# A change to a kernel

A Trainium2 kernel in Tile. Each change is traced through the code before it is run; then its result is given, and at the end why.

## The reference

~~~python
import numpy as np
def setup_inputs():
    batch, m, k, n = 16, 512, 512, 512
    return {
        "a": np.random.randn(batch, k, m).astype(np.float32),
        "b": np.random.randn(batch, k, n).astype(np.float32),
    }
def reference(a: np.ndarray, b: np.ndarray) -> np.ndarray:
    return np.matmul(a.transpose(0, 2, 1), b).astype(np.float32)
import numpy as _np_drawn
_drawn = setup_inputs
def setup_inputs():
    _np_drawn.random.seed(125490926)
    return _drawn()
~~~

## The kernel

This version passes the check below.

~~~python
from contextlib import ExitStack
import concourse.bass as bass
import concourse.tile as tile
from concourse import bass_utils, mybir
from concourse._compat import with_exitstack
@with_exitstack
def kernel_body(
    ctx: ExitStack,
    tc: tile.TileContext,
    a: bass.AP,
    b: bass.AP,
    out: bass.AP,
):
    nc = tc.nc
    P = 128
    batch, K, M = a.shape
    _, _, N = b.shape
    f32 = mybir.dt.float32
    bf = mybir.dt.bfloat16
    G = 2
    Q = P // G
    R = K // Q
    V = 2
    RV = R // V
    T = M // P
    H = T // 2
    pairs = batch // G
    in_v = [x.rearrange("(pair g) (q r) m -> pair (g q) r m", g=G, r=R) for x in (a, b)]
    in0_v = [x.rearrange("batch (p r) m -> batch p r m", r=RV) for x in (a, b)]
    top_v = [x[0][0:P].rearrange("p m -> p () m") for x in (a, b)]
    low_v = [x[0][P:K].rearrange("(p r) m -> p r m", r=RV - 1) for x in (a, b)]
    out_v = out.rearrange("(pair g) (c t) n -> pair c g t n", g=G, t=T)
    NX = 4
    NO = pairs - 1
    pool = ctx.enter_context(tc.tile_pool(name="sb", bufs=1))
    psum = ctx.enter_context(tc.tile_pool(name="ps", bufs=1, space=bass.MemoryType.PSUM))
    done = pool.tile([1, 96], f32, name="done")
    dve_done, act_done = done[:, 0:2 * pairs], done[:, 2 * pairs:3 * pairs]
    x_ts = [pool.tile([P, R, M], f32, name=f"x{j}") for j in range(NX)]
    abf_ts = [pool.tile([P, RV, M], bf, name=f"abf{v}") for v in range(V)]
    bbf_ts = [pool.tile([P, RV, N], bf, name=f"bbf{v}") for v in range(V)]
    o_ts = [pool.tile([P, G, T, N], f32, name=f"o{j}") for j in range(NO)]
    ps_ts = [[psum.tile([P, 2, N], f32, name=f"ps{g}{h}") for h in range(H)] for g in range(G)]
    s_x = [tc.alloc_semaphore(f"s_x{j}") for j in range(NX)]
    s_f = [tc.alloc_semaphore(f"s_f{j}") for j in range(2)]
    s_h = tc.alloc_semaphore("s_h")
    s_o0 = tc.alloc_semaphore("s_o0")
    s_o = tc.alloc_semaphore("s_o")
    s_in = tc.alloc_semaphore("s_in")
    s_cast = tc.alloc_semaphore("s_cast")
    s_v = tc.alloc_semaphore("s_v")
    s_mm = tc.alloc_semaphore("s_mm")
    s_ev = [tc.alloc_semaphore(f"s_ev{h}") for h in range(H)]
    s_out = tc.alloc_semaphore("s_out")
    with tc.tile_critical(no_gpsimd_drain=True):
        for j in range(2):
            nc.sync.dma_start(x_ts[j][:, 0:1, :], top_v[j]).then_inc(s_f[j], 16)
            nc.sync.dma_start(x_ts[j][:, 1:RV, :], low_v[j]).then_inc(s_f[j], 16)
        for j in range(2):
            nc.sync.dma_start(x_ts[j][:, RV:R, :], in0_v[j][1]).then_inc(s_x[j], 16)
        for n in range(2, 2 * pairs):
            if n >= NX:
                nc.sync.wait_ge(s_in, n - NX + 1)
            src, x = in_v[n % 2][n // 2], x_ts[n % NX]
            if n < 2 * pairs - 1:
                nc.sync.dma_start(x[:], src).then_inc(s_x[n % NX], 16)
            else:
                nc.sync.dma_start(x[:, 0:RV, :], src[:, 0:RV, :]).then_inc(s_h, 16)
                nc.sync.dma_start(x[:, RV:R, :], src[:, RV:R, :]).then_inc(s_x[n % NX], 16)
        nc.sync.wait_ge(s_h, 16)
        for i in range(pairs - 1):
            nc.sync.wait_ge(s_out, i + 1)
            nc.sync.dma_start(out_v[i], o_ts[i % NO][:]).then_inc(s_o if i else s_o0, 16)
        for u in range(G):
            if u:
                nc.vector.wait_ge(s_mm, H)
            for j, bf_ts in enumerate((abf_ts, bbf_ts)):
                nc.vector.wait_ge(s_x[j] if u else s_f[j], 16 if u else 32)
                nc.vector.tensor_copy(
                    out=bf_ts[0][:], in_=x_ts[j][:, u * RV:(u + 1) * RV, :]
                ).then_inc(s_cast, 1)
                if u == G - 1:
                    nc.vector.memset(dve_done[:, j:j + 1], 0.0).then_inc(s_in, 1)
        for i in range(1, pairs):
            for v in range(V):
                if i == 1 and v == 0:
                    nc.vector.wait_ge(s_mm, G * H)
                if i > 1 and v == 0:
                    nc.vector.wait_ge(s_v, G * (i - 1))
                if i > 1 and v == 1:
                    nc.vector.wait_ge(s_mm, G * H * i)
                for n in (2 * i, 2 * i + 1):
                    last = n == 2 * pairs - 1
                    if last and v == 0:
                        nc.vector.wait_ge(s_h, 16)
                    if last and v == 1 or not last and v == 0:
                        nc.vector.wait_ge(s_x[n % NX], 16 * (n // NX + 1))
                    nc.vector.tensor_copy(
                        out=(bbf_ts if n % 2 else abf_ts)[v][:],
                        in_=x_ts[n % NX][:, v * RV:(v + 1) * RV, :],
                    ).then_inc(s_cast, 1)
                    if v == V - 1:
                        nc.vector.memset(dve_done[:, n:n + 1], 0.0).then_inc(s_in, 1)
        for h in range(H):
            nc.tensor.sem_inc(s_ev[h], 1)
        with nc.tensor.Fori(0, G):
            a_m = abf_ts[0][:].rearrange("p r (c t) -> p r t c", t=T)
            nc.tensor.wait_ge(s_cast, 2).then_inc(s_cast, -2)
            for t in range(T):
                h = t // 2
                if t % 2 == 0:
                    nc.tensor.wait_ge(s_ev[h], 1).then_inc(s_ev[h], -1)
                for r in range(RV):
                    mm = nc.tensor.matmul(
                        ps_ts[0][h][:, t % 2, :],
                        a_m[:, r, t],
                        bbf_ts[0][:, r, :],
                        start=(r == 0),
                        stop=(r == RV - 1),
                    )
                if t % 2:
                    mm.then_inc(s_mm, 1)
        with nc.tensor.Fori(0, pairs - 1):
            for v in range(V):
                nc.tensor.wait_ge(s_cast, 2).then_inc(s_cast, -2)
                for t in range(T):
                    h = t // 2
                    if v == 0 and t % 2 == 0:
                        nc.tensor.wait_ge(s_ev[h], 1).then_inc(s_ev[h], -1)
                    for r in range(RV):
                        for g in range(G):
                            rows = slice(g * Q, (g + 1) * Q)
                            a_m = abf_ts[v][rows, r, :].rearrange("p (c t) -> p t c", t=T)
                            mm = nc.tensor.matmul(
                                ps_ts[g][h][:, t % 2, :],
                                a_m[:, t],
                                bbf_ts[v][rows, r, :],
                                start=(v == 0 and r == 0),
                                stop=(v == V - 1 and r == RV - 1),
                            )
                            if v == 0 and t == T - 1 and r == RV - 1:
                                mm.then_inc(s_v, 1)
                            if v == V - 1 and t % 2 and r == RV - 1:
                                mm.then_inc(s_mm, 1)
        for i in range(pairs):
            if i == NO:
                nc.scalar.wait_ge(s_o0, 16)
            if i == 0:
                for g in range(G):
                    for h in range(H):
                        nc.scalar.wait_ge(s_mm, H * g + h + 1)
                        nc.scalar.copy(
                            out=o_ts[0][:, g, 2 * h:2 * h + 2, :], in_=ps_ts[0][h][:]
                        ).then_inc(s_ev[h], 1)
            for h in range(H if i else 0):
                for g in range(G):
                    nc.scalar.wait_ge(s_mm, G * H * i + G * h + g + 1)
                    ev = nc.scalar.copy(
                        out=o_ts[i % NO][:, g, 2 * h:2 * h + 2, :], in_=ps_ts[g][h][:]
                    )
                ev.then_inc(s_ev[h], 1)
            nc.scalar.memzero(act_done[:, i:i + 1]).then_inc(s_out, 1)
    with tc.tile_critical(sync_engine=mybir.EngineType.Pool, no_gpsimd_drain=True):
        nc.gpsimd.wait_ge(s_o0, 16)
        nc.gpsimd.wait_ge(s_o, 16 * (pairs - 2))
    tc.no_sync_barrier()
    nc.sync.dma_start(out_v[pairs - 1], o_ts[(pairs - 1) % NO][:])
_INS = ['a', 'b']
_OUTS = [((16, 512, 512), 'float32')]
def kernel(**inputs):
    import numpy as _np
    import concourse.bacc as _bacc
    import concourse.tile as _tile
    from concourse import mybir as _mybir
    from concourse.bass_utils import run_bass_kernel_spmd as _run
    nc = _bacc.Bacc("TRN2", target_bir_lowering=False, num_devices=1)
    arrays, args = {}, []
    for name in _INS:
        a = _np.ascontiguousarray(inputs[name])
        if a.dtype.kind in "iu":
            a = a.astype(_np.int64)
        arrays[f"in_{name}_dram"] = a
        args.append(nc.dram_tensor(f"in_{name}_dram", a.shape, _mybir.dt.from_np(a.dtype), kind="ExternalInput").ap())
    for i, (shape, dtype) in enumerate(_OUTS):
        dt = _mybir.dt.from_np(_np.dtype(dtype))
        args.append(nc.dram_tensor(f"out_{i}_dram", shape, dt, kind="ExternalOutput").ap())
    with _tile.TileContext(nc) as tc:
        kernel_body(tc, *args)
    r = _run(nc, [arrays], core_ids=[0])
    got = tuple(r.results[0][f"out_{i}_dram"] for i in range(len(_OUTS)))
    return got[0]
~~~

## The check

Each version is built for the chip and then run in the instruction-level simulator with its race detector on. The run must end, and the outputs must be finite and agree with the reference within bounds. A version can fail by a data race, a semaphore race, a deadlock, NaN or inf, wrong values, a read of memory that it has not written, or a refusal by the build. The simulator fills memory that was never written with NaN and refuses most reads of bytes that still belong to an earlier tile. Tile gives a tile its slot at its first write; tiles of one tag take their slots in the order in which the code first writes them, while other ready work may be reordered; a deadlock over slots is found when the kernel is built. The race detector takes semaphore waits and drains, with what follows from them, as order. Queue order serves between TensorE's matmuls and transposes, except in the row-tile case below; on another engine it does not order a compute instruction's write after an earlier compute instruction's read, whatever the distance. It also counts as data races, when nothing orders them, two engines on one PSUM bank and 32-partition quadrant, reads included; two matmuls from different row tiles of one tiling mode into one bank and quadrant; and two Pool instructions in which different Q7 cores both read or both write the same 16 partitions, the cores being counted from each operand's start partition. A wait on an engine's compute instruction covers its earlier compute instructions. Most reads of SBUF or PSUM bytes last written under another tensor's name are refused, padding included.

## Change 1, to the kernel above

~~~diff
--- before.py
+++ after.py
@@ -55,6 +55,7 @@
     with tc.tile_critical(no_gpsimd_drain=True):
         for j in range(2):
             nc.sync.dma_start(x_ts[j][:, 0:1, :], top_v[j]).then_inc(s_f[j], 16)
+        for j in range(2):
             nc.sync.dma_start(x_ts[j][:, 1:RV, :], low_v[j]).then_inc(s_f[j], 16)
         for j in range(2):
             nc.sync.dma_start(x_ts[j][:, RV:R, :], in0_v[j][1]).then_inc(s_x[j], 16)
~~~

### Trace

1. The diff has one hunk, in the first critical section, on the sync queue. A second `for j in range(2):` splits the loop that issues the first loads. The issue order was top0, low0, top1, low1; it becomes top0, top1, low0, low1. Touched: `x_ts[0]`, `x_ts[1]` rows r = 0 and r = 1..RV-1, semaphores `s_f[0]` and `s_f[1]`. No shape, index, tag or count changes.

2. Constants. P = 128, K = 512, Q = 64, R = 8, V = 2, RV = 4, T = 4, H = 2, pairs = 8, NX = 4, NO = 7. `top_v[j]` is batch 0 rows 0..127 as [128, 1, 512]; `low_v[j]` is rows 128..511 as [128, 3, 512]. Destinations are `x[:, 0:1, :]` and `x[:, 1:4, :]`. They are disjoint in the free dimension, so no order between the two is needed. The low load's source and destination evaluate `j` from the new loop header, which sits directly above the `low_v[j]` line. Does the split leave `j` stale at 1 for the low loads? No: the added header rebinds it to 0 and 1, and the line keeps its inner indentation.

3. Semaphore totals. `s_f[0]` gets top0 and low0, 16 each, 32 in all; `s_f[1]` gets top1 and low1, 32. The only waits are on the vector queue at u = 0: `nc.vector.wait_ge(s_x[j] if u else s_f[j], 16 if u else 32)`. Two DMAs in flight share one semaphore; can the wait pass on a partial mix? The Trainium skill's DMA page states that an intermediate value does not tell which bytes landed, while each DMA adds its full 16 only on completion. Here 32 is the whole sum of all increments ever made to `s_f[j]`, so it can be met only when both have landed. Issue order is irrelevant to that.

4. Does interleaving put another semaphore's DMA between two of one semaphore's? Yes, top1 now goes between top0 and low0, but it counts on `s_f[1]`. No wait sits on the sync queue among these six loads, so nothing can block: the first sync wait is `nc.sync.wait_ge(s_in, n - NX + 1)` at n = 4.

5. Next loads: `x_ts[j][:, RV:R, :]` with `s_x[j]` += 16, rows 4..7, disjoint from rows 0..3. The vector wait at u = 1 is `s_x[j]` at 16. The next increment of `s_x[0]` is at n = 4, after `s_in` >= 1, which comes from a memset after the u = 1 cast of j = 0. So value 16 comes only from the first half load. At n = 4 the vector wait is 16*(4//4+1) = 32, matching.

6. Reuse of slot 0 at n = 4 overwrites rows 0..7. Are the u = 0 cast's reads covered? `s_in` is incremented by the memset following the u = 1 cast on the vector queue, and a wait on an engine's compute instruction covers its earlier compute instructions. Both casts of x0 precede it. For n = 5, `s_in` >= 2 comes after the u = 1 cast of x1. Unchanged by the hunk, and the new order of loads only precedes it.

7. First compute: casts at u = 0 add 2 to `s_cast`; TensorE waits 2 and subtracts 2. Cast row layout: batch 0's K rows are split as r = 0 -> row p, r = 1..3 -> row 128 + 3p + (r-1). A and b use the same mapping, so each contraction pairs equal k; all 512 rows are summed once. Values do not change.

8. Middle and last trips. n = 8 waits for `s_in` >= 5, n = 14 for 11, and n = 15 for 12 with the split on `s_h` and `s_x[3]`. `s_x[3]` gets n = 3, 7, 11, 15: 64, and the last wait is 16*(15//4+1) = 64. Output loads, `s_o0` 16 and `s_o` 96 = 16*(8-2), do not involve the changed lines.

9. Legality and space. No operand is new: the four DMAs carry the same fp32 source and destination as before, on SP with equal dtypes. No tile is added; x tiles are written under their own names before the casts read them. The first write of `x_ts[1]` now precedes the low write of `x_ts[0]`, but the order of first writes among tiles (x0, then x1) stays, and each has its own name and slot.

10. Weighing. The riskiest access is the cast of `x_ts[0][:, 0:4, :]`, now with low0 issued later, behind top1. It is closed by the wait for 32 on `s_f[0]`, the total of exactly its two loads. Only the arrival time of x0's second part moves. The forecast is a pass.

Verdict before the run: it passes the check (chance of passing: 97 in 100).

### Result

The version passed the check. It also gave the right result on a Trainium2 chip.

## Why change 1 passed

A near version deadlocked:

~~~text
DeadlockException: Deadlock detected!
simulate(): machine quiescent with 19 timeline(s) still parked — deadlock:
  core 0 I-132: parked on SemWait { wait: SyncWait { sync_type: semaphore, id: 104, ant_name: Some("s_f0"), wait_mode: sem_ge_imm, wait_value: Some(32), wait_reg: None }, receive_overhead_ns: 7 }
  core 0 I-219: parked on SemWait { wait: SyncWait { sync_type: semaphore, id: 110, ant_name: Some("s_cast"), wait_mode: sem_ge_imm, wait_value: Some(2), wait_reg: None }, receive_overhead_ns: 12 }
[cut]
~~~

From that version to this one:

~~~diff
--- before.py
+++ after.py
@@ -53,8 +53,8 @@
     s_ev = [tc.alloc_semaphore(f"s_ev{h}") for h in range(H)]
     s_out = tc.alloc_semaphore("s_out")
-    nc.sync.dma_start(x_ts[0][:, 0:1, :], top_v[0])
     with tc.tile_critical(no_gpsimd_drain=True):
         for j in range(2):
-            if j: nc.sync.dma_start(x_ts[j][:, 0:1, :], top_v[j]).then_inc(s_f[j], 16)
+            nc.sync.dma_start(x_ts[j][:, 0:1, :], top_v[j]).then_inc(s_f[j], 16)
+        for j in range(2):
             nc.sync.dma_start(x_ts[j][:, 1:RV, :], low_v[j]).then_inc(s_f[j], 16)
         for j in range(2):
~~~

The place most easily broken is the vector queue's first wait, `nc.vector.wait_ge(s_x[j] if u else s_f[j], 16 if u else 32)`. It needs both first loads of slot `j` to have landed and to have counted on `s_f[j]`. After the split, `nc.sync.dma_start(x_ts[j][:, 0:1, :], top_v[j]).then_inc(s_f[j], 16)` and the low load still each add 16 for `j` = 0 and 1. The total is 32 per semaphore, so 32 is met only when both have finished, whatever order they were issued in. The rule comes from the code's counts. The DMA page of the Trainium skill adds that only a DMA's full 16 means its data has landed.

The near version issued top0 before the critical section with no `then_inc`, and `if j:` skipped the counted load for `j` = 0. `s_f[0]` could then reach only 16. The message shows I-132 parked on `s_f0` with wait value 32. I-219, parked on `s_cast` with value 2, is likely the TensorE wait behind the casts that never ran. Restoring the counted load for both `j` gives back the missing 16.

The trace in hindsight. The forecast was right, and step 3 decided it: 32 is the sum of all increments of `s_f[j]`. Its words "each DMA adds its full 16 only on completion" are false. By the DMA page, on HWDGE the issuing sequencer writes 16 − k at once and each of the k engines adds 1 as its data lands; only the full 16 marks completion. The conclusion stands, because 32 needs every one of those increments from both loads. Step 10's "Only the arrival time of x0's second part moves" is also too narrow: top1 is now issued ahead of low0, so its arrival can move too, which the wait for 32 on `s_f[1]` covers. The other counts hold on recount: `s_in` 1, 2, 5, 11 and 12, `s_x[3]` 64, `s_o` 96, and rows 128 + 3p + (r-1). The pass settles the doubts about the rebinding of `j`, the interleaving of top1 and the slot order.

To carry over, when DMAs that share a semaphore are reordered or moved, recount every increment to that semaphore against its wait value: a wait for the exact total survives any issue order as long as no load is moved behind a wait that itself depends on that total, but can never be met if one load loses its `then_inc`; it hung here, where that load stood before the critical section.
